# A change to a kernel

A Trainium2 kernel in raw Bass. Each change is traced through the code before it is run; then its result is given, and at the end why.

## The inputs

From the reference program:

~~~python
D_MODEL = 2048
BATCH = 1
SEQ = 256
DEPTH = 1
GMLP_WIDTH = 1024
GMLP_GROUPS = 8
GMLP_GROUP_DIM = GMLP_WIDTH // GMLP_GROUPS
CHUNK = 128
ATTN_HEADS = 8
HEAD_DIM = 128
ATTN_WIDTH = ATTN_HEADS * HEAD_DIM
Q_LORA_RANK = 512
IDX_HEADS = 16
IDX_HEAD_DIM = 64
IDX_ROPE_DIM = 32
INDEX_TOPK = 256
QUERY_BLOCK = 128
ROPE_THETA = 10000.0
FFN_HIDDEN = -(-8 * D_MODEL // (3 * 256)) * 256
N_MOD = 6
NORM_EPS = 1e-6
COL_UV = 0
COL_QLAT = COL_UV + 2 * GMLP_WIDTH
COL_K = COL_QLAT + Q_LORA_RANK
COL_V = COL_K + ATTN_WIDTH
COL_KIDX = COL_V + ATTN_WIDTH
COL_IDXW = COL_KIDX + IDX_HEAD_DIM
COL_GATE = COL_IDXW + IDX_HEADS
IN_COLS = COL_GATE + 2 * D_MODEL
DEPTH_2 = 2
N_A_LAYERS = DEPTH_2 // 2
N_B_LAYERS = DEPTH_2 - N_A_LAYERS
RMS_EPS = 1e-6
E_A = D_MODEL
POOL_WINDOWS = (2, 4, 8, 16)
N_POOL_GROUPS = len(POOL_WINDOWS)
POOL_GROUP_DIM = E_A // N_POOL_GROUPS
HEADS_PER_GROUP = D_MODEL // HEAD_DIM
DILATED_PAIRS = ((128, 1), (512, 4), (2048, 16))
NEG_INF = -1e30
def setup_inputs(seed=0):
    out = dict(first_inputs(seed))
    for name, value in second_inputs(seed + 1).items():
        if name != "x":
            out[name + "_2"] = value
    return out
def setup_inputs(seed=0):
    import zlib
    import numpy as np
    out = dict(_drawn_inputs(seed))
    spreads = {}
    factors = {'gmlp_ln_b': 8.0, 'kidx_ln_b': 5.438, 'norm_kv_2': 3.58, 'norm_b_2': 3.432}
    for name, (base, spread) in spreads.items():
        noise = np.random.default_rng([zlib.crc32(name.encode()), seed]).standard_normal(out[name].shape)
        drawn = base * np.exp(spread * noise) if base else spread * noise
        out[name] = __import__('jax').numpy.asarray(drawn.astype(out[name].dtype))
    for name, factor in factors.items():
        out[name] = (out[name] * factor).astype(out[name].dtype)
    return out
~~~

## The kernel

This version passes the check below. Parts that the changes do not touch are left out, as marked.

~~~python
from contextlib import ExitStack, contextmanager
import numpy as np
import concourse.bass as bass
from concourse import mybir
F32 = mybir.dt.float32
F32R = mybir.dt.float32r
BF16 = mybir.dt.bfloat16
ALU = mybir.AluOpType
ACT = mybir.ActivationFunctionType
AX_X = mybir.AxisListType.X
P = 128
TT = 2
T = TT * P
D = 2048
KD = D // P
N = 512
UNIT = 1024
RING = 4
GW = 1024
HEADS1, HEADS2, HD = 8, 16, 128
# ... lines 21 to 26 left out
NG = 3
# ... lines 28 to 44 left out
Q_HEADS = 4
Q_TILES = HEADS2 // Q_HEADS * NG
# ... lines 47 to 53 left out
HALF_TILES = KD // 2
# ... lines 55 to 81 left out
START_SLOTS, LATE_SLOTS = 6, 4
# ... lines 83 to 85 left out
LATE_SUMS = [LATE[b * KD + KD - 1] + 3 * half for b in range(LATE_WIDE) for half in range(2)]
# ... lines 87 to 94 left out
TILES_BEFORE_OUT_A = TILES_BEFORE_DOWN + 4 + 8
TILES_BEFORE_OUT_B = TILES_BEFORE_OUT_A + 4 + 8 + Q_TILES + 4
TURNED_BEFORE_FFN = 2 + KD // 2 + 2 * 4
KX_COPIED = KD // 2 + 1
# ... lines 99 to 111 stand in the diff
    def at(self, name, div=1):
        n = self.n.get(name, 0) // div
        step = self.steps.get(name, 0)
        if self.turn is None or not step:
            return n
        assert step % div == 0
        return self.turn * (step // div) + n
    def up(self, name, k=1, div=1):
        self.n[name] = self.n.get(name, 0) + k
        return self.at(name, div)
# ... lines 122 to 125 left out
    def loop(self, engine, turns, **steps):
        first = dict(self.n)
        self.steps = steps
        with engine.Fori(0, turns) as turn:
            self.turn = turn
            yield turn
        self.turn, self.steps = None, {}
        done = {k: v - first.get(k, 0) for k, v in self.n.items() if v != first.get(k, 0)}
        assert done == steps, (done, steps)
        for k, s in steps.items():
            self.n[k] = first.get(k, 0) + turns * s
def two_blocks(nc, x_in, fm_in, row_in, table_in, mask1_in, mask2_in, pool_in, ws_in, kidx_in,
               wa, wb, wc, out):
    with ExitStack() as ctx:
        def sem(name):
            return ctx.enter_context(nc.semaphore(name))
        top = [nc.sbuf_base + 127 & ~127]
        def sb(name, shape, dt=F32, at=None):
            size = int(np.prod(shape[1:])) * (2 if dt == BF16 else 4)
            if at is None:
                at = top[0] + 31 & ~31
                top[0] = at + size
            return nc.alloc_sbuf_tensor_at(name, shape, dt, offset=at)
        raw = sb("raw", [P, RING, UNIT])
# ... lines 150 to 154 left out
        tok = sb("tok", [P, 2, TT, N])
# ... lines 156 to 162 left out
        ropeC = sb("ropeC", [P, TT, HD])
        ropeS = sb("ropeS", [P, TT, HD])
# ... lines 165 to 180 left out
        h_at = top[0]
        Hh = sb("Hh", [P, KD, T], F32R)
        Hl = sb("Hl", [P, KD, T], F32R)
        free = top[0]
        KB = 1024
# ... lines 186 to 231 left out
        late_raw = [sb(f"late_raw{i}", [P, UNIT], at=at) for i, at in enumerate(
            (q_at, q_at + 4 * KB, x_at, x_at + 8 * KB))]
        hidh = sb("hidh", [P, FK, T], F32R, at=free)
        hidl = sb("hidl", [P, FK, T], F32R, at=free + FK * T * 4)
        macc_end = sb("macc_end", [P, UNIT], at=free + 2 * FK * T * 4)
        fmix = sb("fmix", [P, TT, D], at=h_at)
        gm2 = sb("gm2", [P, D], at=h_at + 16 * KB)
        zh = sb("zh", [P, KD, T], F32R, at=free)
        zl = sb("zl", [P, KD, T], F32R, at=free + 16 * KB)
        hbh = sb("hbh", [P, KD, T], F32R, at=free + 32 * KB)
        hbl = sb("hbl", [P, KD, T], F32R, at=free + 48 * KB)
        top[0] = free + 64 * KB
        u = sb("u", [P, TT, N])
        ph = sb("ph", [P, 4, T], F32R)
        pl = sb("pl", [P, 4, T], F32R)
# ... lines 247 to 253 stand in the diff
        top[0] = free + 64 * KB
# ... lines 255 to 261 stand in the diff
            end1, top[0], free + 2 * FK * T * 4 + UNIT * 4, nc.sbuf_usable_end)
        acc = ctx.enter_context(nc.psum_tensor("acc", [P, 4, N], F32))
        tb = ctx.enter_context(nc.psum_tensor("tb", [P, 4, N], F32))
# ... lines 265 to 285 left out
        acc_free = [sem(f"acc_free{i}") for i in range(4)]
        tb_free = [sem(f"tb_free{i}") for i in range(4)]
        tok_ready = sem("tok_ready")
# ... lines 289 to 294 stand in the diff
        hid_split = sem("hid_split")
        u_turned = sem("u_turned")
        u_taken = sem("u_taken")
# ... lines 298 to 321 left out
        s_ready = sem("s_ready")
# ... lines 323 to 325 left out
        o_ready = sem("o_ready")
# ... lines 327 to 361 left out
        blocks_out = sgt[:].rearrange("p a (j m) -> p (a j) m", j=2)
# ... lines 363 to 367 left out
        def _(sp):
            sp.dma_start(fm[:], fm_in).then_inc(fm_loaded, 16)
            c = Counts()
            def load(src):
# ... lines 372 to 377 left out
                sp.dma_start(raw[:, s, 0:src.shape[-1]], src).then_inc(raw_loaded[s], 16)
# ... lines 379 to 426 left out
        def _(pool):
# ... lines 428 to 454 left out
            for n in range(FT):
                pool.wait_ge(hid_blocks, n + 1)
                for i in range(4):
# ... lines 458 to 463 stand in the diff
            def split(units, n_wide=UNIT):
                for _ in range(units):
                    n = 4 * 80 if c.n.get("unit", 0) in NARROW else n_wide
                    c.up("raw", MODS.get(c.n.get("unit", 0), 0))
                    r, s = c.slot("raw", RING), c.slot("unit", RING)
                    act.wait_ge(raw_loaded[r], c.at("raw", RING) * 16 + 16)
                    c.up("raw")
                    act.wait_ge(unit_used, c.at("unit") + 1)
                    act.activation(hi[:, s, 0:n], raw[:, r, 0:n], ACT.Copy).then_inc(hi_ready, 1)
                    c.up("unit")
            def split_to(unit, n=UNIT):
                split(unit - c.n.get("unit", 0), n)
# ... lines 476 to 493 left out
            def copy_tile(dst, k):
                for b in range(2):
                    act.wait_ge(tr_copy, c.up("copy"))
                    act.activation(dst[:, cols(k + 2 * b, 2), :], tb[:, b, :].rearrange("p (k t) -> p k t", k=2),
                                   ACT.Copy).then_inc(tb_free[b], 1)
            def read_out(dst_of, pair, func=ACT.Copy, scaled=False):
                for tt in range(TT):
                    ins = act.activation(dst_of(tt), acc[:, 2 * pair + tt, :], func,
                                         scale=rstd[:, tt:tt + 1] if scaled else 1.0)
                    ins.then_inc(acc_free[2 * pair + tt], 1)
# ... lines 504 to 517 left out
            def store_gate(i):
                act.wait_ge(row_ready, c.up("row"))
                act.activation(gate_row[:], tb[0:KD, 2, 0:P], ACT.Copy).then_inc(row_copied, 1)
                act.wait_ge(row_copied, i + 1)
                act.sem_inc(tb_free[2], 1)
# ... lines 523 to 535 left out
            def put_by(part):
                finished(4 if part == 0 else 2 + 2 * part + 1)
                for tt in range(TT):
                    b = 2 * (part % 2) + tt
                    act.activation(part_at(part, tt), acc[:, b, :], ACT.Copy).then_inc(acc_free[b], 1)
# ... lines 541 to 543 left out
            def scale_first():
# ... lines 545 to 548 left out
                act.activation(Hh[:, 0:2, :], xnT[:, 0:2, :], ACT.Copy).then_inc(in_hi, 1)
# ... lines 550 to 554 left out
            def scale_in(q):
# ... lines 556 to 560 left out
                act.activation(Hh[:, 4 * q:4 * q + 4, :], xnT[:, 4 * q:4 * q + 4, :], ACT.Copy).then_inc(in_hi, 1)
# ... lines 562 to 570 left out
            for n in (slice(0, D // 2), slice(D // 2, D)):
                for tt in range(TT):
                    act.activation(xn[:, tt, n], x[:, tt, n], ACT.Copy, scale=rstd[:, tt:tt + 1]).then_inc(start_normed, 1)
            for k in range(KD // 2):
                act.wait_ge(tr_copy, c.up("copy"))
                act.activation(xnT[:, 2 * k:2 * k + 2, :], tb[:, k % 3, :].rearrange("p (k t) -> p k t", k=2), ACT.Copy)\
                    .then_inc(tb_free[k % 3], 1)
            for b in range(3):
                act.wait_ge(tb_free[b], 1 + len(range(b, KD // 2, 3)))
# ... lines 580 to 613 left out
            act.activation(kxT[0:80, :], tb[0:80, 2, 0:T], ACT.Copy).then_inc(tb_free[2], 1)
            split_to(K3B)
            act.wait_ge(tr_copy, c.up("copy"))
            act.activation(kx[:], tb[:, 2, 0:TT * 80].rearrange("p (t n) -> p t n", t=TT), ACT.Copy).then_inc(tb_free[2], 1)
# ... lines 618 to 633 left out
            act.wait_ge(tr_copy, c.up("copy"))
            act.activation(kT2[0:64, 0, :], tb[0:64, 2, 0:T], ACT.Copy)
            act.activation(kT2[64:128, 1, :], tb[64:128, 2, 0:T], ACT.Copy).then_inc(tb_free[2], 1)
# ... lines 637 to 658 left out
            for upto in range(GATES0 + 10, MERGE0 + 6):
# ... lines 660 to 669 left out
                if since_turn == 0 and 0 <= turn_of < HEADS1:
                    act.wait_ge(tr_copy, c.up("copy"))
                    act.activation(pt1[:], tb[:, 1, 0:384], ACT.Copy).then_inc(tb_free[1], 1)
# ... lines 673 to 709 left out
            act.wait_ge(half_done, c.up("half"))
# ... lines 711 to 749 left out
            def hidden_hi(n, turned):
                act.wait_ge(hid_turned, turned)
                for tt in range(TT):
                    act.activation(hidh[:, cols(n * 4, 4), tt * P:(tt + 1) * P].rearrange("p k (i t) -> p k i t", i=4),
                                   turned_half(tt), ACT.Copy).then_inc(hid_hi, 1)
# ... lines 755 to 780 left out
            for tt in range(TT):
                if tt == 0:
                    act.wait_ge(half_done, c.up("half"))
# ... lines 784 to 800 left out
            for kt in range(2):
                act.wait_ge(tr_split, c.up("split"))
                act.activation(Hh[:, kt, :], tb[:, kt, 0:T], ACT.Copy, scale=vec("norm_a", kt)).then_inc(first_normed, 1)
# ... lines 804 to 836 left out
            with c.loop(act, 2, unit=16, raw=16, split=4, acc0=1, acc1=1) as i:
                for e in range(2):
                    split(7)
                    n = c.up(f"acc{e}")
                    for tt in range(TT):
                        act.wait_ge(acc_free[2 * e + tt], n + 1)
                        act.activation(x[:, tt, cols((i * 2 + e) * N, N)], tok[:, e, tt, :], ACT.Copy)
                        ins = act.activation(junk[:, tt, :], tok[:, e, tt, :], ACT.Square, accum_out=ssqp[:, tt, cols(i * 2 + e, 1)])
# ... lines 845 to 849 left out
                        take_hi(hbh, k, b, lambda j: vec("norm_b", k + j))
                        if b == 0:
                            split(1)
# ... lines 853 to 873 stand in the diff
                    act.wait_ge(att_ready, c.up("att"))
                    ins = act.activation(att2[:, at], att2[:, at], ACT.Exp, bias=nmax[:, tt:tt + 1],
                                         accum_out=esum[:, tt:tt + 1])
                ins.then_inc(exp_ready, 1)
            def take_keys(head):
                split_to(SCORES_AT[head] + 3 + 4)
                act.wait_ge(tr_copy, c.up("copy"))
                act.activation(pt2[:], tb[:, 3, 0:384], ACT.Copy).then_inc(tb_free[3], 1)
            def gate(i):
# ... lines 883 to 922 stand in the diff
            gate(3)
            take_hi_tile(Hh, 12)
            act.wait_ge(s_ready, HEADS1 + HEADS2)
            act.wait_ge(s_ready, HEADS1 + HEADS2)
            for i in range(2):
                act.dma_start(nf[:, i * GW:(i + 1) * GW], row_in[2 + i].partition_broadcast(P)).then_inc(row_loaded, 16)
            c.n["acc0"] = c.n["acc1"] = TILES_BEFORE_OUT_B // 2
# ... lines 930 to 953 left out
        def _(dve):
            c = Counts()
            def chain(ins):
                ins.then_inc(dve_chain, 1)
                dve.wait_ge(dve_chain, c.up("chain"))
            def split(units, n_wide=UNIT):
                for _ in range(units):
                    n = 4 * 80 if c.n.get("unit", 0) in NARROW else n_wide
                    if c.n.get("unit", 0) in TAKES:
                        add_up_block()
                    for q, kt in START_AT.get(c.n.get("unit", 0), ()):
                        start_unit(q, kt)
                    if c.n.get("unit", 0) in LATE:
                        late_unit(LATE.index(c.n["unit"]))
                    r, s = c.slot("raw", RING), c.slot("unit", RING)
                    dve.wait_ge(hi_ready, c.up("unit"))
                    dve.tensor_tensor(lo[:, s, 0:n], raw[:, r, 0:n], hi[:, s, 0:n].bitcast(F32), ALU.subtract)\
                        .then_inc(unit_split, 1)
                    c.up("raw")
            def split_to(unit, n=UNIT):
                split(unit - c.n.get("unit", 0), n)
            def tile_done(ahead=RING):
                dve.wait_ge(unit_used, c.at("unit") + (RING - ahead))
            def late_unit(i):
# ... lines 978 to 992 left out
                else:
                    s = c.slot("raw", RING)
                    dve.wait_ge(raw_loaded[s], c.at("raw", RING) * 16 + 16)
# ... lines 996 to 1013 left out
            def gated_gain(gate, gain):
                dve.tensor_tensor(fG[:], modfm[:, gate:gate + KD], vec(gain, 0, KD), ALU.mult).then_inc(gate_ready, 1)
# ... lines 1016 to 1026 left out
            def base_of(tt):
                chain(dve.tensor_reduce(ssq[:, tt], ssqp[:, tt, 0:3], AX_X, ALU.add))
# ... lines 1029 to 1031 left out
            def sum_squares(parts=4):
                chain(dve.tensor_reduce(ssq[:], ssqp[:, :, 0:parts], AX_X, ALU.add))
            def layer_norm_stats(src, chunks):
                for tt in range(TT):
                    for i, chunk in enumerate(chunks):
                        ins = dve.bn_stats(stats[:, tt, i, :], src(tt, chunk))
                chain(ins)
                for tt in range(TT):
                    ins = dve.bn_aggr(mv[:, tt, :], stats[:, tt, 0:len(chunks), :])
                chain(ins)
# ... lines 1042 to 1048 stand in the diff
                for tt in range(TT):
                    at, tmp, o = h4(src(tt) if src else acc[:, 2 * pair + tt, 0:width]), h4(sgt[:, tt, 0:width]), h4(dst(tt))
                    ins = dve.tensor_tensor(tmp[:, :, 0:half], at[:, :, half:rot], spread(sin[:, tt, 0:half]), ALU.mult)
                    if tt == 1:
                        chain(ins)
                    dve.tensor_tensor(tmp[:, :, half:rot], at[:, :, 0:half], spread(sin[:, tt, half:rot]), ALU.mult)
                    ins = dve.tensor_tensor(o[:, :, 0:rot], at[:, :, 0:rot], spread(cos[:, tt, 0:rot]), ALU.mult)
                    if rot < dim:
                        ins = dve.tensor_copy(o[:, :, rot:dim], at[:, :, rot:dim])
                    if src is None:
                        ins.then_inc(acc_free[2 * pair + tt], 1)
                for tt in range(TT):
                    tmp, o = h4(sgt[:, tt, 0:width]), h4(dst(tt))
# ... lines 1062 to 1068 stand in the diff
                                            src_hi[:, cols(k, 2), :].bitcast(F32), ALU.subtract)
                else:
                    for j in range(2):
                        ins = dve.scalar_tensor_tensor(dst[:, cols(k + j, 1), :], tb[:, b:b + 1, j * T:(j + 1) * T], gain(j),
                                                       src_hi[:, cols(k + j, 1), :].bitcast(F32), ALU.mult, ALU.subtract)
                if last:
                    ins.then_inc(tb_free[b], 1)
            def take_lo_tile(dst, src_hi, k, gain=None, banks=(0, 1)):
                for i, b in enumerate(banks):
                    dve.wait_ge(tr_hi, c.up("hi"))
                    take_lo(dst, src_hi, k + 2 * i, b, gain and (lambda j, i=i: gain(2 * i + j)))
            def masked_scores(att, parts, tokens):
                for dst, scores, mask, free in parts:
                    ins = dve.scalar_tensor_tensor(dst, scores, SCALE, mask, ALU.mult, ALU.add)
                    if free is not None:
                        ins.then_inc(free, 1)
# ... lines 1085 to 1105 left out
            def start_rows(m):
                half, s = m // HALF_TILES, m % START_SLOTS
# ... lines 1108 to 1129 left out
            def start_base(i):
                pair = pair_of(i)
                dve.wait_ge(mod_summed, i + 1)
                dve.tensor_tensor(pair(modfm[:, 0:8]), pair(tb[:, 3, BASE_COLS:BASE_COLS + 8]), pair(vec("b_mod", 0, 8)), ALU.add)                    .then_inc(mod_based, 1)
            def start_pair_input(i):
                k = 2 * i
                pair = pair_of(i)
# ... lines 1137 to 1165 left out
            for b in range(3):
                dve.wait_ge(tb_free[b], 1 + len(range(b, KD // 2, 3)))
# ... lines 1168 to 1176 left out
            dve.tensor_tensor(Hl[:, 0:2, :], xnT[:, 0:2, :], Hh[:, 0:2, :].bitcast(F32), ALU.subtract).then_inc(in_split, 1)
# ... lines 1178 to 1180 left out
            def add_part(q, part, pair, last):
                dve.wait_ge(unit_used, RING + last + 1)
                for tt in range(TT):
                    dve.wait_ge(acc_free[2 * (part % 2) + tt], part // 2 + 2)
                    dve.tensor_tensor(part_at(part, tt), acc[:, 2 * pair + tt, :], part_at(part, tt), ALU.add)                        .then_inc(acc_free[2 * pair + tt], 1)
# ... lines 1186 to 1203 left out
            for tt in range(TT):
                dve.tensor_scalar(tok[:, 0, tt, :], tb[:, tt, :], rstd[:, tt:tt + 1], None, ALU.mult)\
                    .then_inc(tb_free[tt], 1)
# ... lines 1207 to 1216 left out
            dve.wait_ge(tb_free[2], 1 + len(range(2, KD // 2, 3)) + 2)
# ... lines 1218 to 1226 left out
            def turn_query(t):
                split_to(QI3 + 4 * t + 5)
                tile_done(3)
                dve.wait_ge(tr_copy, TOK_TURNED[t])
                dve.wait_ge(tok_ready, t + 2)
# ... lines 1232 to 1236 left out
            def add_uv(part):
# ... lines 1238 to 1240 left out
                dve.sem_inc(uv_summed, 1)
# ... lines 1242 to 1245 left out
            keys = (slice(T, T + P), slice(0, T))
# ... lines 1247 to 1277 left out
            def gate_u(first):
                for g in range(first, first + 4):
# ... lines 1280 to 1285 left out
                    if g % 2 == 1:
                        ins.then_inc(tb_free[b], 1)
# ... lines 1288 to 1310 left out
            def attended(head):
                dve.wait_ge(o_ready, c.up("o"))
                for tt in range(TT):
                    ins = dve.tensor_scalar(O1[:, tt, cols(head * HD, HD)], tb[:, 2, tt * P:(tt + 1) * P],
                                            resum[:, tt:tt + 1], None, ALU.mult)
                ins.then_inc(tb_free[2], 1)
            for head in range(HEADS1 + 1):
                if head < HEADS1:
                    split_to(HEAD_AT[head] + 5)
                    dve.wait_ge(tr_copy, COPIES_BEFORE_K2 - HEADS1 + head)
                    dve.wait_ge(s_ready, c.up("s"))
# ... lines 1322 to 1340 left out
            def merge_b(j):
# ... lines 1342 to 1349 left out
                ins.then_inc(tok_ready, 1)
# ... lines 1351 to 1361 left out
            def gated_tile(dst, gains, pair, col):
                dve.wait_ge(gate_loaded, 16 if gains is gm1 else 32)
                for tt in range(TT):
                    dve.wait_ge(evac, c.up("evac"))
                    dve.tensor_tensor(dst[:, tt, cols(col, N)], acc[:, 2 * pair + tt, :], gains[:, cols(col, N)], ALU.mult)\
                        .then_inc(acc_free[2 * pair + tt], 1)
# ... lines 1368 to 1417 left out
            split_x(0).then_inc(tb_free[0], 1)
            dve.sem_inc(tb_free[1], 1)
            split(1)
            for k in range(1, KD // 2):
# ... lines 1422 to 1425 left out
                split_x(k).then_inc(tb_free[(k + 1) % 4], 1)
# ... lines 1427 to 1435 left out
            def hidden(units=6):
                split(units)
                tile_done(2)
                for tt in range(TT):
                    dve.tensor_tensor(tok[:, 0, tt, :], acc[:, 2 + tt, :], sgt[:, tt, :], ALU.mult).then_inc(acc_free[2 + tt], 1)
# ... lines 1441 to 1450 stand in the diff
                hidden_lo(n - 1, TT * (n - 1))
                hidden()
            add_bias(GATE_F, KD)
            gated_gain(GATE_F, "g_post_ffn")
            with c.loop(dve, FT - FFN_MOD, unit=16, raw=16, hidden=1) as n:
# ... lines 1456 to 1484 left out
            for kt in range(2):
                dve.wait_ge(first_normed, kt + 1)
                dve.scalar_tensor_tensor(Hl[:, kt, :], tb[:, kt, 0:T], vec("norm_a", kt), Hh[:, kt, :].bitcast(F32),
                                         ALU.mult, ALU.subtract).then_inc(tb_free[kt], 1)
# ... lines 1489 to 1501 left out
            def pooled_group(g, first=8):
# ... lines 1503 to 1508 left out
                for b in range(2):
                    dve.sem_inc(tb_free[2 + b], 1)
# ... lines 1511 to 1530 left out
                for tt in range(TT):
                    dve.tensor_tensor(tok[:, 1, tt, :], tb[:, 2 + tt, :], sgt[:, tt, :], ALU.mult).then_inc(tb_free[2 + tt], 1)
# ... lines 1533 to 1537 left out
            with c.loop(dve, 2, unit=16, raw=16, hi=4) as i:
                for e in range(2):
# ... lines 1540 to 1545 left out
                    for b in range(2):
                        k = t * 4 + 2 * b
                        dve.wait_ge(tr_hi, c.up("hi"))
                        take_lo(Hl, Hh, k, b, lambda j: vec("norm_kv", k + j), last=False)
# ... lines 1550 to 1553 left out
            dve.wait_ge(evac, c.up("evac", 4))
            sum_squares()
            rms(D)
            for table in (ropeC, ropeS):
# ... lines 1558 to 1578 stand in the diff
                by_group = lambda ap: ap.rearrange("p (g t) -> p g t", t=P)
                masked_scores(att2, (
                    (att2[:, 0:2 * T], tb[:, 0, :], mask2[:, 0:2, :].rearrange("p g t -> p (g t)"), tb_free[0]),
                    (att2[:, 2 * T:S1], tb[:, 1, 0:T], mask2[:, 2, :], tb_free[1]),
                    (att2[:, S1:S1 + P], tb[:, 2, 0:P], mask2[:, 0, P:T], None),
                    (by_group(att2[:, S1 + P:]), by_group(tb[:, 2, P:NG * P]), mask2[:, 1:, P:T], tb_free[2])),
                    ((1, slice(0, S1)), (0, slice(S1, S1 + NG * P))))
                dve.wait_ge(exp_ready, c.up("exp"))
                dve.reciprocal(resum[:], esum[:])
                for g in range(1, NG):
                    for at, w in ((0, T), (S1, P)):
                        ins = dve.tensor_tensor(att2[:, at:at + w], att2[:, at:at + w], att2[:, at + g * w:at + (g + 1) * w],
                                                ALU.add)
                        if g == 1 and at:
                            chain(ins)
                ins.then_inc(p_ready, 1)
            def attended(head):
                split_to(SCORES_AT[head] + 4 + 4)
                dve.wait_ge(o_ready, c.up("o"))
# ... lines 1598 to 1604 stand in the diff
                    dve.wait_ge(acc_free[2 * (i % 2) + tt], (TILES_BEFORE_OUT_B - 4 + i) // 2 + 2)
                    ins = dve.tensor_tensor(tok[:, 0, tt, :], O2[:, tt, i * N:(i + 1) * N], sgt[:, tt, :], ALU.mult)
                ins.then_inc(tok_ready, 1)
# ... lines 1608 to 1644 stand in the diff
            take_lo_tile(Hl, Hh, 12)
            for i in range(3):
                split(8)
                tile_done()
# ... lines 1649 to 1660 left out
            for tt in range(TT):
                if tt == 0:
                    dve.wait_ge(half_done, c.up("half"))
# ... lines 1664 to 1672 left out
        def _(pe):
            c = Counts()
            pe.sem_inc(unit_used, RING)
            pe.sem_inc(mod_read, 2)
            pe.sem_inc(hi_ready, FIRST_UNITS)
            pe.sem_inc(unit_split, FIRST_UNITS)
            for b in range(4):
                pe.sem_inc(acc_free[b], 1)
                pe.sem_inc(tb_free[b], 1)
# ... lines 1682 to 1692 left out
            def open_tile(pair, n=N):
                for tt in range(TT):
                    pe.wait_ge(acc_free[2 * pair + tt], c.at(f"acc{pair}") + 1)
                c.up(f"acc{pair}")
                return lambda tt: acc[:, 2 * pair + tt, 0:n]
            def unit(dst, h, l, k, kts, n, first, last, between=None):
# ... lines 1699 to 1701 left out
                pe.wait_ge(unit_split, c.at("raw"))
# ... lines 1703 to 1705 left out
            def tile(h, l, pair, units, n=N, kts=2, k=0, dst=None, before={}, after={}, between=None):
                if dst is None:
                    dst = open_tile(pair, n)
                for i in range(units):
                    if i in before:
                        before[i]()
                    unit(dst, h, l, k + kts * i, kts, n, i == 0, i == units - 1, between if i == 0 else None)
                    if i in after:
                        after[i]()
# ... lines 1715 to 1739 left out
            def read_out(pair):
                for tt in range(TT):
                    pe.wait_ge(acc_free[2 * pair + tt], c.at(f"acc{pair}") + 1)
            def taken(*banks):
                for b in banks:
                    pe.wait_ge(tb_free[b], c.at(f"tb{b}") + 1)
# ... lines 1746 to 1748 left out
            def transpose_pair(src, b, done):
# ... lines 1750 to 1753 left out
                ins.then_inc(done, 1)
# ... lines 1755 to 1757 left out
            def transpose_tok(slot, done):
                transpose_tile(lambda tt: tok[:, slot, tt, :], done)
            def turned(slot, done=tr_copy):
                pe.wait_ge(tok_ready, c.up("tok"))
                transpose_tok(slot, done)
# ... lines 1763 to 1788 left out
            def sum_rows(m):
                half, s = m // HALF_TILES, m % START_SLOTS
# ... lines 1791 to 1797 left out
            def sum_half(half):
                pe.wait_ge(mod_used, start_used((half + 1) * HALF_TILES))
# ... lines 1800 to 1819 left out
            def index_unit(q):
# ... lines 1821 to 1823 left out
                pe.wait_ge(unit_split, c.at("raw"))
# ... lines 1825 to 1877 left out
            def index_weights():
# ... lines 1879 to 1881 left out
                ins.then_inc(tr_copy, 1)
# ... lines 1883 to 1885 left out
            def index_keys():
# ... lines 1887 to 1890 left out
                ins.then_inc(tr_copy, 1)
# ... lines 1892 to 1936 left out
            def scores(head):
                fill(0)
                pe.matmul(tb[:, 0, 0:T], qT[:, head, P:T], kT[:, head, :], start=True, stop=True)
                pe.matmul(tb[:, 0, T:T + P], qT[:, head, 0:P], kT[:, head, 0:P], start=True, stop=True)\
                    .then_inc(s_ready, 1)
            def key_major(head):
# ... lines 1943 to 1946 left out
                ins.then_inc(tr_copy, 1)
            def output(head):
# ... lines 1949 to 1953 left out
                pe.matmul(tb[:, 2, HD:2 * HD], pt1[:, P:T], vh(1), start=False, stop=True).then_inc(o_ready, 1)
# ... lines 1955 to 1971 left out
            def turn_y(k):
                if k < 4:
                    src = lambda tt, j: z[:, tt, GW + (2 * k + j) * P:GW + (2 * k + j + 1) * P]
                else:
                    if k % 2 == 0:
                        taken(2)
                    src = lambda tt, j: O1[:, tt, (2 * k - 8 + j) * P:(2 * k - 7 + j) * P]
# ... lines 1979 to 2020 left out
            tile(Hh, Hl, 0, 8, before={k: (lambda k=k: pe.wait_ge(*split_by[k])) for k in range(KD // 2)},
                 after={k: (lambda k=k: turn_x(k + 3)) for k in range(KD // 2 - 3)})
# ... lines 2023 to 2027 left out
            for t in range(4):
                if t == 0:
                    tile(hidh, hidl, 0, FK // 2, before={i: (lambda n=n: pe.wait_ge(hid_split, n)) for i, n in ((0, FT - 1), (FK // 2 - 2, FT))},
                         after={1: lambda: gate_rows_out(1)})
# ... lines 2032 to 2069 left out
            pooling_group(0, before={k: (lambda k=k: pe.wait_ge(*split_by[k])) for k in range(KD // 2)},
                          after={k: (lambda k=k: turn_x3(k + 3)) for k in range(KD // 2 - 3)},
                          between=lambda: pe.wait_ge(*second_x3))
            with c.loop(pe, 3, unit=20, raw=20, acc0=1, acc1=1, tb0=1, tb1=1, tb2=2, tb3=2) as g:
                pooling_group(g + 1, after={1: last_group})
            with c.loop(pe, 2, unit=16, raw=16, acc0=1, acc1=1, tb0=2, tb1=2):
                for e in range(2):
# ... lines 2077 to 2079 left out
                        transpose_tok(1 - e, tr_split)
                    tile(zh, zl, e, 8, before={6: split_now}, after={1: last_tile})
            def last_out():
# ... lines 2083 to 2105 stand in the diff
                fill(3)
                S1 = NG * T
                for i, at in enumerate((0, P, S1)):
                    ins = pe.transpose(tb[:, 3, i * P:(i + 1) * P], att2[:, at:at + P], ident[:])
                ins.then_inc(tr_copy, 1)
            def output(head):
                taken(3)
                fill(2)
                vh = lambda tt: v2[:, tt, head * HD:(head + 1) * HD]
                pe.matmul(tb[:, 2, 0:HD], pt2[:, T:T + P], vh(0), start=True, stop=True)
                pe.matmul(tb[:, 2, HD:2 * HD], pt2[:, 0:P], vh(0), start=True, stop=False)
                pe.matmul(tb[:, 2, HD:2 * HD], pt2[:, P:T], vh(1), start=False, stop=True).then_inc(o_ready, 1)
            def attention_after(unit):
                for head in range(HEADS2):
                    if unit == SCORES_AT[head] + 3:
# ... lines 2121 to 2129 stand in the diff
                if unit in GATE_TURNED_AT:
                    turned(0, tr_split)
            for t in range(Q_TILES + 4):
                tile(hbh, hbl, t % 2, 8, after={i: (lambda u=QB + 8 * t + i: attention_after(u)) for i in range(8)})
            for t in range(4):
                if t == 0:
                    tile(Hh, Hl, 0, 8, before={6: split_now}, after={1: lambda: turned(0, tr_split)})
                elif t < 3:
                    tile(Hh, Hl, t % 2, 8)
                else:
                    tile_by_halves(Hh, Hl, 1, 8)
# ... lines 2141 to 2145 left out
def _rope(dim):
    inv = 1.0 / (np.float32(10000.0) ** (np.arange(0, dim, 2, dtype=np.float32) / np.float32(dim)))
    ang = np.arange(T, dtype=np.float32)[:, None] * inv[None, :].astype(np.float32)
    cos, sin = np.cos(ang), np.sin(ang)
# ... lines 2150 to 2159 left out
def _layout(a):
# ... lines 2161 to 2181 left out
    keys, values, us, vs = (at_k, at_k + N), (at_v, at_v + N), (0, N), (GW, GW + N)
# ... lines 2183 to 2208 left out
    stream, at, first = [wmod[0:RING_MODS], wa[0:min(MODS)]], RING_MODS, min(MODS)
    for unit in sorted(MODS):
        stream += [wa[first:unit], wmod[at:at + 1]]
        at, first = at + 1, unit
# ... lines 2213 to 2233 left out
~~~

## The check

Each version is built for the chip and then run in the instruction-level simulator with its race detector on. The run must end, and the outputs must be finite and agree with the reference within bounds. A version can fail by a data race, a semaphore race, a deadlock, NaN or inf, wrong values, a read of memory that it has not written, or a refusal by the build. The simulator fills memory that was never written with NaN and refuses most reads of bytes that still belong to an earlier tile.

## Change 1, to the kernel above

~~~diff
--- before.py
+++ after.py
@@ -99,13 +99,10 @@
 TOK_TURNED = KX_COPIED + 2, KX_COPIED + 4, KX_COPIED + 7, KX_COPIED + 9
 COPIES_BEFORE_K2 = TOK_TURNED[3] + 4 + HEADS1
 QB = A_UNITS
-QUERIES_AT = {n: QB + 24 * (n // 3) + (13, 19, 27)[n % 3] for n in range(Q_TILES)}
-SCORES_AT = {h: QB + 24 * (h // Q_HEADS + 1) + 5 + 6 * (h % Q_HEADS) for h in range(HEADS2)}
+SCORES_AT = {h: QB + 24 * (h // Q_HEADS + 1) + 9 + 6 * (h % Q_HEADS) for h in range(HEADS2)}
 GATE_B = QB + B_UNITS
-GATE_TURNED_AT = [GATE_B + 13, GATE_B + 19, GATE_B + 27]
-def copies_with(n):
-    b, g = divmod(n, NG)
-    return COPIES_BEFORE_K2 + 8 + 2 * (n + 1) + (0 if b == 0 else 4 * (b - 1) + 1 + g + (g == 2))
+GATE_TURNED_AT = [GATE_B + 12, GATE_B + 18, GATE_B + 30]
+MOVED = 16 * 16
 class Counts:
     def __init__(self):
         self.n, self.turn, self.steps = {}, None, {}
@@ -247,7 +244,7 @@
         uT = sb("uT", [P, 4, T])
         inverses = sb("inverses", [P, max(WINDOWS)])
         sums = [u[:].rearrange("p a (b t) -> p (a b) t", b=2), tok[:, 0].rearrange("p a (b t) -> p (a b) t", b=2)]
-        k2T = sb("k2T", [P, HEADS2, T], at=free)
+        k2T = sb("k2T", [P, HEADS2 // Q_HEADS, 4, TT * P], at=free)
         v2 = sb("v2", [P, TT, D], at=free + 16 * KB)
         nf = sb("nf", [P, D], at=free)
         xg = sb("xg", [P, TT, 3 * N], at=free + 16 * KB)
@@ -255,7 +252,8 @@
         O2 = sb("O2", [P, TT, D])
         top[0] = max(top[0], free + 64 * KB + 4 * KB + 8 * KB + 6 * KB)
         mask2 = sb("mask2", [P, NG, T])
-        qT2 = [sb(f"qT2_{i}", [P, Q_HEADS * NG, T], at=h_at + i * 20 * KB) for i in range(2)]
+        qT2 = [[sb(f"qT2_{i}_{g}", [P, 4, TT * P], at=h_at + at * KB) for g, at in enumerate(ats)]
+               for i, ats in enumerate(((0, 4, 16), (8, 24, 28)))]
         att2 = sb("att2", [P, NG * 384])
         pt2 = sb("pt2", [P, 384], at=tok_at + TT * N * 4)
         assert max(end1, top[0], free + 2 * FK * T * 4 + UNIT * 4) <= nc.sbuf_usable_end, (
@@ -289,6 +287,12 @@
         tr_split = sem("tr_split")
         tr_hi = sem("tr_hi")
         tr_copy = sem("tr_copy")
+        keys_rotated = sem("keys_rotated")
+        key_blocks = sem("key_blocks")
+        keys_moved = sem("keys_moved")
+        queries_rotated = sem("queries_rotated")
+        query_blocks = sem("query_blocks")
+        queries_moved = sem("queries_moved")
         hid_blocks = sem("hid_blocks")
         hid_turned = sem("hid_turned")
         hid_hi = sem("hid_hi")
@@ -458,6 +462,21 @@
                     for j in range(4):
                         pool.dma_start(blocks_in[32 * j:32 * j + 32, i, :], blocks_out[32 * i:32 * i + 32, j, :])\
                             .then_inc(hid_turned, 16)
+            for n in range(HEADS2 // Q_HEADS):
+                pool.wait_ge(key_blocks, n + 1)
+                for i in range(4):
+                    for j in range(4):
+                        pool.dma_start(k2T[32 * j:32 * j + 32, n, i, :], blocks_out[32 * i:32 * i + 32, j, :])\
+                            .then_inc(keys_moved, 16)
+            for n in range(Q_TILES):
+                b, g = divmod(n, NG)
+                if b > 1 and g == 0:
+                    pool.wait_ge(s_ready, HEADS1 + Q_HEADS * (b - 1))
+                pool.wait_ge(query_blocks, n + 1)
+                for i in range(4):
+                    for j in range(4):
+                        pool.dma_start(qT2[b % 2][g][32 * j:32 * j + 32, i, :], blocks_out[32 * i:32 * i + 32, j, :])\
+                            .then_inc(queries_moved, 16)
         @block.scalar
         def _(act):
             c = Counts()
@@ -853,21 +872,11 @@
             split(1)
             root()
             act.wait_ge(rstd_ready, c.at("var"))
-            with c.loop(act, 4, unit=16, raw=16, copy=2) as i:
-                split(6)
-                copy_tile(k2T, i * 4)
-                split(8)
+            with c.loop(act, 4, unit=16, raw=16) as i:
+                split(14)
                 tile_done()
                 read_out(lambda tt: v2[:, tt, cols(i * N, N)], 1, scaled=True)
                 split(2)
-            def take_queries(n):
-                b, g = divmod(n, NG)
-                split_to(QUERIES_AT[n] + 5)
-                for bank in range(2):
-                    act.wait_ge(tr_copy, c.up("copy"))
-                    k = 2 * bank * NG + g
-                    act.activation(qT2[b % 2][:, k:k + NG + 1:NG, :], tb[:, bank, :].rearrange("p (k t) -> p k t", k=2), ACT.Copy)\
-                        .then_inc(tb_free[bank], 1)
             def exponents(head):
                 split_to(SCORES_AT[head] + 5)
                 for tt, at in ((1, slice(0, NG * T)), (0, slice(NG * T, NG * (T + P)))):
@@ -883,40 +892,30 @@
                 split_to(GATE_B + 8 * i + 12)
                 tile_done()
                 read_out(lambda tt: sgt[:, tt, :], i % 2, ACT.Silu, scaled=True)
-            for b in range(HEADS2 // Q_HEADS + 1):
+            for b in range(1, HEADS2 // Q_HEADS + 1):
                 head = Q_HEADS * (b - 1)
                 if b > 1:
+                    take_keys(head - 2)
+                    exponents(head - 1)
                     take_keys(head - 1)
-                if b > 0:
-                    take_queries(3 * b - 1)
-                    exponents(head)
                 if b == 4:
+                    act.wait_ge(queries_moved, MOVED * Q_TILES)
                     gate(0)
-                if b > 0:
-                    take_keys(head)
-                    exponents(head + 1)
-                if b < 4:
-                    take_queries(3 * b)
-                else:
+                exponents(head)
+                take_keys(head)
+                if b == 4:
                     split_to(GATE_TURNED_AT[0] + 4)
                     take_hi_tile(Hh, 0)
-                if b > 0:
-                    take_keys(head + 1)
+                    gate(1)
+                exponents(head + 1)
+                take_keys(head + 1)
                 if b == 4:
-                    gate(1)
-                if b > 0:
-                    exponents(head + 2)
-                if b < 4:
-                    take_queries(3 * b + 1)
-                else:
                     split_to(GATE_TURNED_AT[1] + 4)
                     take_hi_tile(Hh, 4)
-                if b > 0:
-                    take_keys(head + 2)
-                if b == 4:
-                    gate(2)
-                if b > 0:
-                    exponents(head + 3)
+                exponents(head + 2)
+            take_keys(HEADS2 - 2)
+            gate(2)
+            exponents(HEADS2 - 1)
             take_keys(HEADS2 - 1)
             split_to(GATE_TURNED_AT[2] + 4)
             take_hi_tile(Hh, 8)
@@ -1042,7 +1041,7 @@
                 dve.tensor_scalar(var[:], mv[:, :, 1:2].rearrange("p t a -> p (t a)"), EPS, None, ALU.add)\
                     .then_inc(var_ready, 1)
                 inverse_root()
-            def rotate(pair, dst, heads, dim, half, cos, sin, width=N, src=None):
+            def rotate(pair, dst, heads, dim, half, cos, sin, width=N, src=None, done=tok_ready):
                 h4 = lambda ap: ap.rearrange("p (h d) -> p h d", h=heads)
                 spread = lambda ap: ap.unsqueeze(1).to_broadcast([P, heads, ap.shape[-1]])
                 rot = 2 * half
@@ -1062,7 +1061,15 @@
                     ins = dve.tensor_tensor(o[:, :, 0:rot], o[:, :, 0:rot], tmp[:, :, 0:rot], ALU.add)
                     if tt == 0:
                         chain(ins)
-                ins.then_inc(tok_ready, 1)
+                ins.then_inc(done, 1)
+            def turn_blocks(out_of, done):
+                for tt in range(TT):
+                    ins = dve.transpose(out_of(tt), tok[:, 0, tt, :].rearrange("p (k j c) -> p j k c", k=4, j=4))
+                ins.then_inc(done, 1)
+            def head_major(tt):
+                return blocks_out[:, :, tt * P:(tt + 1) * P].rearrange("p j (k t) -> p j k t", k=4)
+            def head_minor(tt):
+                return blocks_out.rearrange("p j (t s k) -> p j s k t", s=TT, k=4)[:, :, tt]
             def take_lo(dst, src_hi, k, b, gain=None, last=True):
                 if gain is None:
                     ins = dve.tensor_tensor(dst[:, cols(k, 2), :], tb[:, b, :].rearrange("p (k t) -> p k t", k=2),
@@ -1441,10 +1448,7 @@
                 n = c.up("hidden")
                 for tt in range(TT):
                     dve.wait_ge(acc_free[2 + tt], n + (TILES_BEFORE_OUT // 2 + 3))
-                for tt in range(TT):
-                    ins = dve.transpose(blocks_out[:, :, tt * P:(tt + 1) * P].rearrange("p j (k t) -> p j k t", k=4),
-                                        tok[:, 0, tt, :].rearrange("p (k j c) -> p j k c", k=4, j=4))
-                ins.then_inc(hid_blocks, 1)
+                turn_blocks(head_major, hid_blocks)
                 split(10)
             hidden(FFN0 + 18 - c.n["unit"])
             for n in range(1, FFN_MOD):
@@ -1558,21 +1562,26 @@
                 for tt in range(TT):
                     ins = dve.tensor_scalar(table[:, tt, :], table[:, tt, :], rstd[:, tt:tt + 1], None, ALU.mult)
             chain(ins)
-            c.n["copy"] = COPIES_BEFORE_K2
-            with c.loop(dve, 4, unit=16, raw=16, copy=2, chain=2):
+            with c.loop(dve, 4, unit=16, raw=16, chain=2) as n:
                 split(5)
                 tile_done(3)
-                dve.wait_ge(tr_copy, c.at("copy"))
-                c.up("copy", 2)
-                rotate(0, lambda tt: tok[:, 0, tt, :], 4, HD, HD // 2, ropeC, ropeS)
-                split(11)
+                rotate(0, lambda tt: tok[:, 0, tt, :], 4, HD, HD // 2, ropeC, ropeS, done=keys_rotated)
+                split(1)
+                dve.wait_ge(keys_rotated, n + 1)
+                turn_blocks(head_minor, key_blocks)
+                split(10)
+                dve.wait_ge(keys_moved, n * MOVED + MOVED)
             dve.wait_ge(mask_loaded, 16)
             S1 = NG * T
             def turn_queries(n):
                 split_to(QB + 8 * n + 11)
                 dve.wait_ge(unit_used, RING + QB + 8 * n + 8)
-                dve.wait_ge(tr_copy, copies_with(n - 1) if n else COPIES_BEFORE_K2 + 8)
-                rotate(n % 2, lambda tt: tok[:, 0, tt, :], 4, HD, HD // 2, ropeC, ropeS)
+                if n > 0:
+                    dve.wait_ge(queries_moved, MOVED * n)
+                rotate(n % 2, lambda tt: tok[:, 0, tt, :], 4, HD, HD // 2, ropeC, ropeS, done=queries_rotated)
+                split(1)
+                dve.wait_ge(queries_rotated, n + 1)
+                turn_blocks(head_minor, query_blocks)
             def softmax(head):
                 split_to(SCORES_AT[head] + 5)
                 dve.wait_ge(s_ready, c.up("s"))
@@ -1598,7 +1607,11 @@
                 for tt in range(TT):
                     ins = dve.tensor_scalar(O2[:, tt, cols(head * HD, HD)], tb[:, 2, tt * P:(tt + 1) * P], resum[:, tt:tt + 1],
                                             None, ALU.mult)
-                ins.then_inc(tb_free[2], 1)
+                if head < HEADS2 - 1:
+                    ins.then_inc(tb_free[2], 1)
+                else:
+                    chain(ins)
+                    dve.sem_inc(tb_free[2], 1)
             def gated(i):
                 split_to(GATE_B + 8 * i + 12)
                 for tt in range(TT):
@@ -1608,37 +1621,36 @@
             def gated_lo(i):
                 split_to(GATE_TURNED_AT[i] + 5)
                 take_lo_tile(Hl, Hh, 4 * i)
-            for b in range(HEADS2 // Q_HEADS + 1):
+            turn_queries(0)
+            turn_queries(1)
+            for b in range(1, HEADS2 // Q_HEADS + 1):
                 head = Q_HEADS * (b - 1)
-                if b > 0:
-                    turn_queries(3 * b - 1)
+                turn_queries(3 * b - 1)
                 if b > 1:
+                    attended(head - 2)
+                    softmax(head - 1)
                     attended(head - 1)
-                if b > 0:
-                    softmax(head)
                 if b < 4:
                     turn_queries(3 * b)
                 else:
+                    dve.wait_ge(query_blocks, Q_TILES)
                     gated(0)
-                if b > 0:
-                    attended(head)
+                softmax(head)
+                attended(head)
+                if b < 4:
                     softmax(head + 1)
-                if b == 4:
+                    turn_queries(3 * b + 1)
+                    attended(head + 1)
+                else:
                     gated_lo(0)
-                if b > 0:
+                    gated(1)
+                    softmax(head + 1)
                     attended(head + 1)
-                if b < 4:
-                    turn_queries(3 * b + 1)
-                else:
-                    gated(1)
-                if b > 0:
-                    softmax(head + 2)
-                if b == 4:
                     gated_lo(1)
-                if b > 0:
-                    attended(head + 2)
-                    softmax(head + 3)
+                softmax(head + 2)
             gated(2)
+            attended(HEADS2 - 2)
+            softmax(HEADS2 - 1)
             attended(HEADS2 - 1)
             gated_lo(2)
             gated(3)
@@ -2083,23 +2095,26 @@
                 read_out(1)
                 transpose_tok(1, tr_split)
             tile(Hh, Hl, 0, 8, before={6: split_now}, after={1: last_out})
-            tile(Hh, Hl, 1, 8, after={1: lambda: turned(0)})
-            with c.loop(pe, 3, unit=16, raw=16, acc0=1, acc1=1, tb0=1, tb1=1, tok=1):
+            tile(Hh, Hl, 1, 8)
+            with c.loop(pe, 3, unit=16, raw=16, acc0=1, acc1=1):
                 tile(Hh, Hl, 0, 8)
-                tile(Hh, Hl, 1, 8, after={1: lambda: turned(0)})
-            def turned_queries(n):
-                pe.wait_ge(tok_ready, c.up("tok"))
-                transpose_tok(0, tr_copy)
+                tile(Hh, Hl, 1, 8)
             def scores(head):
-                q = lambda g, at, n: qT2[head // Q_HEADS % 2][:, head % Q_HEADS * NG + g, at:at + n]
-                k = lambda n: k2T[:, head, 0:n]
+                b, at = head // Q_HEADS, head % Q_HEADS
+                if head == 0:
+                    pe.wait_ge(keys_moved, MOVED * (HEADS2 // Q_HEADS))
+                if head % Q_HEADS == 0:
+                    pe.wait_ge(queries_moved, MOVED * NG * (b + 1))
+                by_token = lambda ap: ap.rearrange("p i (t s k) -> p s k (i t)", s=TT, k=Q_HEADS)[:, :, at]
+                queries, keys = [by_token(qT2[b % 2][g]) for g in range(NG)], by_token(k2T[:, b])
                 fill(0)
                 fill(1)
                 for g in range(NG):
-                    pe.matmul(tb[:, g // 2, (g % 2) * T:(g % 2 + 1) * T], q(g, P, P), k(T), start=True, stop=True)
+                    pe.matmul(tb[:, g // 2, (g % 2) * T:(g % 2 + 1) * T].rearrange("p (s t) -> p s t", s=TT), queries[g][:, 1], keys,
+                              start=True, stop=True)
                 fill(2)
                 for g in range(NG):
-                    ins = pe.matmul(tb[:, 2, g * P:(g + 1) * P], q(g, 0, P), k(P), start=True, stop=True)
+                    ins = pe.matmul(tb[:, 2, g * P:(g + 1) * P], queries[g][:, 0], keys[:, 0], start=True, stop=True)
                 ins.then_inc(s_ready, 1)
             def key_major(head):
                 pe.wait_ge(p_ready, c.up("p"))
@@ -2121,9 +2136,6 @@
                         key_major(head)
                     if unit == SCORES_AT[head] + 4:
                         output(head)
-                for n in range(Q_TILES):
-                    if unit == QUERIES_AT[n]:
-                        turned_queries(n)
                 for head in range(HEADS2):
                     if unit == SCORES_AT[head]:
                         scores(head)
~~~

### Trace

1. Hunks in order.
 - Constants: SCORES_AT moves from +5 to +9, GATE_TURNED_AT becomes 12/18/30, and MOVED=256. `copies_with` and QUERIES_AT go.
 - Buffers: k2T becomes [P,4,4,256]. qT2 becomes six 4 KB tiles at h_at.
 - Six new semaphores.
 - Pool: 16 block DMAs per key tile (4 tiles) and per query tile (12).
 - ACT: the bank 0/1 copies go and the heads are reordered.
 - DVE: `rotate` takes `done`; `turn_blocks` and two layouts are added; waits on moves; `chain` in the last `attended`; new order.
 - PE: key and query transposes go; `scores` uses strided views.

2. Layout. `blocks_out` is sgt as [P,4,256]. The 32x32 transpose puts tok[32i+t, tt, k*128+32j+c] at partition 32i+c, block j. With `head_minor`, m = 8t+4s+k. The DMA writes k2T[32j+c, n, i, m]. Hence partition d holds head 4n+k and token 128s+32i+t. In `scores`, "(i t)" merges i (step 256) with t (step 8, count 32); 32*8=256, so the merge is regular. Keys are [p,2,128] and queries[:,1] is tokens 128..255. The output "p (s t)" has the old column order. Values agree.

3. Operands. The DVE transpose output is j 256, k 1, t 8, three free dims, with input order j,k,c; both are fp32 in SBUF. A block DMA names 32 partitions in dim 0 only. `by_token(qT2[b % 2][g])` rearranges a handle without `[:]`; the programming model shows `tensor.rearrange`, though builder behaviour leaves small doubt.

4. Does a rotate overwrite sgt (its tmp) while DMAs still read it? Keys: DVE ends each trip on `keys_moved, n * MOVED + MOVED`: 256, 512, 768, 1024. Sixteen DMAs of 16 give 256, and Pool starts the next batch only after the next `key_blocks`, which follows that wait. The Trainium skill's DMA page warns that shared semaphores of in-flight DMAs can fill early; here each threshold is the complete sum of everything issued. Queries: tile 0 follows the 1024 wait; tile n waits 256n, the last 2816. Closed. tok slot 0 is safe by the same chain, since the moves follow the completed transposes.

5. Is rotate to transpose on DVE ordered? The Trainium skill's Vector page says that same-engine read-after-write needs a semaphore. `keys_rotated, n + 1` and `queries_rotated, n + 1` supply it; the increment is on the final add and the tt=0 add is chained. Chain count per key trip is two, as declared. Units: 5+1+10=16.

6. Counters after removals. PE loses one `tok` and two `tr_copy` per tile; DVE increments `done` instead of tok_ready; ACT loses two `copy`. PE's tb0/tb1 fills and ACT's releases vanish together. ACT's loop drops copy=2 and PE's drops tb0, tb1, tok. DVE's absolute copy waits in the key loop and in `turn_queries` are gone.

7. Regions. k2T occupies free..16 KB, the old zh; key_blocks follows `tile_done(3)` after the first Hh tile, past zh's readers. Query set 0 is at 0,4,16 KB and set 1 at 8,24,28; all disjoint within Hh/Hl. Tile 0's DMA follows `unit_used RING+QB+8`, after the K/V tiles. Set reuse: n=6 waits s_ready 8+4 and n=9 waits 8+8, the full count of the group that used the set. PE waits 768, 1536, 2304, 3072 before heads 0,4,8,12, plus 1024 for keys; each is a full sum, and DVE waits for it before any further batch.

8. Gate writes over the sets, with G=GATE_B. Take Q_TILES*8=96 units, so heads 12..15 score at G+9,15,21,27. Hh 0/4 and Hl 0 overlay set 0 (heads 8..11); ACT reaches Hh 0/4 after exponents(12), and DVE reaches Hl 0 after attended(12). Hh 8, Hl 8 and Hl 12 overlay set 1; ACT reaches `take_hi_tile(Hh, 8)` after exponents(15), which follows s_ready 15, and DVE after attended(15). Closed.

9. sgt and tok at the gates. ACT waits queries_moved 3072 before gate(0). DVE waits query_blocks 12 before gated(0) writes tok. gate(1), gate(2), gate(3) each follow a take_hi whose transpose needed the preceding gated tile. Every gated write follows the previous gated_lo.

10. Deadlock, first block. turn_queries 0,1,2 split to QB+12, +20, +28. Tile 3 reaches QB+36 and needs used QB+31 for unit 35. scores(0)@33 needs tile 2 moved, already issued. softmax(0) needs QB+38, whose last unit needs used 33, counted before scores. Good.

11. Middle block B=QB+48: DVE goes 4 (tile 5), 5, 8, 11, 12 (tile 6), 14, 17, 20, 21 (tile 7), 23, 26. PE scores at 3,9,15,21 and key_major three later. Each softmax splits to S+5, so PE can reach S+4. turn_queries(7) sits after softmax, whose p_ready frees key_major@18; its extra unit 20 needs ACT's hi, given by take_keys to 22. attended at 23 needs used 18. Tile 9 opens pair 1 at B+24, freed by tile 7's rotate. Pool's s_ready for n=6 is met at B+3, before B+11. No cycle.

12. Last block. DVE: attended(11) to G+11, gated(0) 12, softmax(12) 14, attended(12) 17, gated_lo(0) 17, gated(1) 20, softmax(13) 20, attended(13) 23, gated_lo(1), softmax(14) 26, gated(2) 28, attended(14) 29, softmax(15) 32, attended(15) 35. PE turns at 12, 18, 30 follow key_major of 12, 13, 15; tok_ready from gated 0, 1, 2 comes earlier, and banks 0/1 were released by that head's softmax. scores(13)@15 needs gated_lo(0), reachable because ACT's take_hi(0) precedes gate(1). take_keys(12) needs key_major@12 only. gated(2) needs used 23 and ACT gate(2), after take_keys(14)@24. Unit G+36 reads Hh tile 8 after DVE's gated_lo(2). No cycle.

13. attended(15) before gated(3) reads O2 of head 15: `chain(ins)` orders it, and the sem_inc after that wait is a completed release. Heads alternate softmax/attended without skipping, so esum, resum and att2 keep their order.

14. Forecast: no fault surfaces. The riskiest access is the rotate's tmp write into sgt beside Pool's block reads, closed by `dve.wait_ge(queries_moved, MOVED * n)` and its key twin. Residual doubt is the handle's rearrange and lines left out.

Verdict before the run: it passes the check (chance of passing: 86 in 100).

### Result

The version passed the check. It also gave the right result on a Trainium2 chip.

## Why change 1 passed

A near version failed with a data race:

~~~text
RaceCondition: Single-core race (core 0)
READ(O2_145) without proper synchronization with prior op WRITE(O2_145) which is DVE instruction #1974, but this READ is only synchronized with DVE instructions through #1970.
Prior Instruction I-9004 : DVE TensorScalarPtr wait:S[o_ready]>=24 out=[dt.float32@O2_145_set+1920:[[4096, 128], [1, 128]]] in=[dt.float32@tb_set+1024:[[2048, 128], [1, 128]], dt.float32@resum_76_set:[[2, 128], [1, 1]]] op0=AluOpType.mult reverse0=False op1=AluOpType.bypass reverse1=False apply_transpose=False is_tensor_scalar_addr=False is_scalar_tensor_tensor=False is_tensor_tensor_scan=False negate_second_output=False 
[cut]
~~~

From that version to this one:

~~~diff
--- before.py
+++ after.py
@@ -1608,5 +1608,9 @@
                     ins = dve.tensor_scalar(O2[:, tt, cols(head * HD, HD)], tb[:, 2, tt * P:(tt + 1) * P], resum[:, tt:tt + 1],
                                             None, ALU.mult)
-                ins.then_inc(tb_free[2], 1)
+                if head < HEADS2 - 1:
+                    ins.then_inc(tb_free[2], 1)
+                else:
+                    chain(ins)
+                    dve.sem_inc(tb_free[2], 1)
             def gated(i):
                 split_to(GATE_B + 8 * i + 12)
~~~

The weak place is head 15's slice of `O2`, written by `attended(HEADS2 - 1)` and read by DVE itself in `gated(3)`. The deciding rule is the Trainium skill's Vector page: program order and DRAIN do not make a same-engine read-after-write safe.

With G = GATE_B, the old schedule had `SCORES_AT[15]` at G+23, so `attended` split to G+31 and `gated(3)` to G+36. Unit G+31 was therefore split after the write. Unit G+35 reuses its slot (RING = 4), and its `hi_ready` needs G+31 used by PE, hence `unit_split` signalled after the write. That ring chain was the protection.

The change moves `SCORES_AT[15]` to G+27. `attended` now splits to G+35, and only unit G+35 follows before `gated(3)`. It proves G+31, which was split before the write.

The near version's message fits: the read of `O2_145` is synchronized only through #1970, while the write at +1920 (15*128), after `o_ready` 24, is #1974. The differing lines, `chain(ins)` and then `dve.sem_inc(tb_free[2], 1)`, make DVE wait for that write.

The trace in hindsight. The forecast was right. Step 13 decided it: `chain(ins)` orders head 15's write before `gated(3)`. It did not show that the shift from G+31 to G+35 had removed the old ring protection, and step 14 ranked the `sgt` moves as riskiest, for which no failing run is shown. Step 3's doubt about `rearrange` on a handle is settled by the build. Steps 6, 11 and 12 lean partly on left-out lines, such as `fill` and ACT's `tile_done`; the pass fits their conclusions.

To carry over. When a schedule shift moves a DVE write closer to a later DVE read of the same bytes, recount which semaphore wait between them proves the write complete; a unit-ring wait need not prove a write made after the split of the unit a full ring earlier.
